# A change to a kernel

A Trainium2 kernel in Tile. Each change is traced through the code before it is run; then its result is given, and at the end why.

## The inputs

From the reference program:

~~~python
D_MODEL = 1024
BATCH = 1
SEQ = 256
DEPTH = 1
CONV_CH = 512
CONV_KERNEL = 31
ATTN_HEADS = 4
ATTN_HEAD_DIM = 64
ATTN_V_DIM = 2 * ATTN_HEAD_DIM
ATTN_WIDTH = ATTN_HEADS * ATTN_V_DIM
MIX_WIDTH = CONV_CH + ATTN_WIDTH
IN_COLS = 2 * CONV_CH + 3 * ATTN_WIDTH
N_EXPERTS = 32
TOP_K = 4
D_FF = D_MODEL
SWIGLU_LIMIT = 7.0
SWIGLU_ALPHA = 1.702
Q_BLOCK = 128
ROW_BLOCK = 256
N_MOD = 6
EPS = 1e-5
kernel_name = "hymba_conformer_diffattn_moe_adaln"
_drawn_inputs = setup_inputs
def setup_inputs(seed: int = 0) -> dict:
    key = jax.random.key(seed)
    ks = jax.random.split(key, 24)
    L, D, E = DEPTH, D_MODEL, N_EXPERTS
    n = lambda k, shape, s: jax.random.normal(k, shape, jnp.float32) * s
    return {
        "x": n(ks[0], (BATCH, SEQ, D), 1.0),
        "c": n(ks[1], (BATCH, D), 1.0),
        "w_ada": n(ks[2], (L, D, N_MOD * D), 0.5 * D ** -0.5),
        "b_ada": n(ks[3], (L, N_MOD * D), 0.02),
        "norm1_g": 1.0 + n(ks[4], (L, D), 0.02),
        "w_in": n(ks[5], (L, D, IN_COLS), D ** -0.5),
        "q_norm_g": 1.0 + n(ks[6], (L, ATTN_HEAD_DIM), 0.02),
        "k_norm_g": 1.0 + n(ks[7], (L, ATTN_HEAD_DIM), 0.02),
        "lambda_q1": n(ks[8], (L, ATTN_HEAD_DIM), 0.1),
        "lambda_k1": n(ks[9], (L, ATTN_HEAD_DIM), 0.1),
        "lambda_q2": n(ks[10], (L, ATTN_HEAD_DIM), 0.1),
        "lambda_k2": n(ks[11], (L, ATTN_HEAD_DIM), 0.1),
        "subln_g": 1.0 + n(ks[12], (L, ATTN_V_DIM), 0.02),
        "conv_w": n(ks[13], (L, CONV_KERNEL, CONV_CH), CONV_KERNEL ** -0.5),
        "conv_b": n(ks[14], (L, CONV_CH), 0.02),
        "conv_ln_g": 1.0 + n(ks[15], (L, CONV_CH), 0.02),
        "conv_ln_b": n(ks[16], (L, CONV_CH), 0.02),
        "w_out": n(ks[17], (L, MIX_WIDTH, D), MIX_WIDTH ** -0.5),
        "norm2_g": 1.0 + n(ks[18], (L, D), 0.02),
        "w_router": n(ks[19], (L, D, E), D ** -0.5),
        "b_router": n(ks[20], (L, E), 0.01),
        "w_gate_up": n(ks[21], (L, E, D, 2 * D_FF), D ** -0.5),
        "b_gate_up": n(ks[22], (L, E, 2 * D_FF), 0.02),
        "w_down": n(ks[23], (L, E, D_FF, D), D_FF ** -0.5),
        "b_down": n(jax.random.fold_in(key, 99), (L, E, D), 0.02),
    }
def setup_inputs(seed=0):
    import zlib
    import numpy as np
    out = dict(_drawn_inputs(seed))
    spreads = {}
    factors = {'norm1_g': 6.111,
     'q_norm_g': 8.0,
     'k_norm_g': 8.0,
     'lambda_q1': 3.524,
     'lambda_k1': 8.0,
     'lambda_q2': 8.0,
     'subln_g': 7.83,
     'conv_b': 8.0,
     'conv_ln_g': 8.0,
     'conv_ln_b': 8.0,
     'norm2_g': 3.878,
     'b_router': 4.593,
     'b_gate_up': 8.0,
     'b_down': 8.0}
    for name, (base, spread) in spreads.items():
        noise = np.random.default_rng([zlib.crc32(name.encode()), seed]).standard_normal(out[name].shape)
        drawn = base * np.exp(spread * noise) if base else spread * noise
        out[name] = __import__('jax').numpy.asarray(drawn.astype(out[name].dtype))
    for name, factor in factors.items():
        out[name] = (out[name] * factor).astype(out[name].dtype)
    return out
~~~

## The kernel

This version passes the check below.

~~~python
import concourse.bass as bass
import concourse.tile as tile
from concourse import mybir
F32 = mybir.dt.float32
BF = mybir.dt.bfloat16
I32 = mybir.dt.int32
AF = mybir.ActivationFunctionType
OP = mybir.AluOpType
AX = mybir.AxisListType
ET = mybir.EngineType
PSUM = bass.MemoryType.PSUM
T = 256
NT = 2
KD = 8
NE = 32
EPS = 1e-5
LAM0 = 0.2
SLOPES = [2.0 ** (-2 * (h + 1)) for h in range(4)]
PC = {}
_n = 0
for _name, _w in (("c", 8), ("n1", 8), ("n2", 8), ("bada", 48), ("cw", 124), ("cb", 4), ("lg", 4), ("lb", 4),
                  ("qg", 1), ("kg", 1), ("sg", 1), ("lam", 256), ("br", 32), ("wr", 256)):
    PC[_name] = (_n, _n + _w)
    _n += _w
NPAR = _n
def hybrid_layer(tc, xT_d, par_d, ada_d, win_d, wout_d, bgu_d, bdn_d, wgu_d, wdn_d, out_d):
    nc = tc.nc
    V, A, G, TE = nc.vector, nc.scalar, nc.gpsimd, nc.tensor
    opened = []
    def pool(**kw):
        p = tc.tile_pool(reuse_waits="tile", **kw)
        r = p.__enter__()
        opened.append((r, p))
        return r
    def close(r):
        i = [j for j, (a, _) in enumerate(opened) if a is r][0]
        opened.pop(i)[1].__exit__(None, None, None)
    cp = pool(name="keep", bufs=1, side="left")
    ringA = pool(name="ringA", bufs=12, side="left")
    mid = pool(name="mid", bufs=1, side="left")
    early = pool(name="early", bufs=1, side="right")
    xT = cp.tile([128, KD, T], F32, name="xT")
    nc.sync.dma_start(xT, xT_d)
    par = mid.tile([128, NPAR], F32, name="par")
    nc.sync.dma_start(par, par_d)
    def pc(name, i=None, j=None):
        a, b = PC[name]
        if i is None:
            return par[:, a:b]
        return par[:, a + i:a + (i + 1 if j is None else j)]
    def chunk(src, pl=None):
        t = (pl or ringA).tile([128, 2048], F32, name="w")
        nc.sync.dma_start(t, src)
        return t
    ADA, WI, WO = {}, {}, {}
    def load_ada(s, q):
        ADA[s, q] = chunk(ada_d[4 * s + q])
    for q in range(4):
        load_ada(1, q)
        load_ada(0, q)
        WI[0, q] = chunk(win_d[q])
    for w in range(3):
        for c in range(2):
            WI[1 + w, c] = chunk(win_d[4 + 2 * w + c])
    bgu = early.tile([NE, 2048], F32, name="s8")
    nc.sync.dma_start(bgu, bgu_d)
    MODS = [(s, q) for s in (4, 3, 2, 5) for q in range(4)]
    for s, q in MODS:
        load_ada(s, q)
    for i in range(2):
        WO[i] = [chunk(wout_d[i, c]) for c in range(2)]
    dgrid = mid.tile([128, 128], I32, name="dgrid")
    G.iota(dgrid, pattern=[[1, 128]], base=0, channel_multiplier=-1)
    iota = cp.tile([128, 64], F32, name="iota")
    G.iota(iota, pattern=[[1, 64]], base=1, channel_multiplier=0, allow_small_or_imprecise_dtypes=True)
    dist = early.tile([128, NT, T], F32, name="dist")
    G.iota(dist, pattern=[[-128, NT], [1, T]], base=0, channel_multiplier=-1,
           allow_small_or_imprecise_dtypes=True)
    identf = cp.tile([128, 128], F32, name="identf")
    V.tensor_scalar(identf, dgrid, 0.0, None, op0=OP.is_equal)
    onesf = mid.tile([128, 2], F32, name="onesf")
    V.memset(onesf, 1.0)
    def rms_scale(ss, n, width, tag, E=V):
        m = mid.tile([128, width], F32, name="rm" + tag)
        E.tensor_scalar(m, ss, 1.0 / n, EPS, op0=OP.mult, op1=OP.add)
        r = (cp if tag == "2" else mid).tile([128, width], F32, name="rr" + tag)
        t = mid.tile([128, width], I32, name="rsi" + tag)
        u = mid.tile([128, width], F32, name="rsu" + tag)
        E.tensor_scalar(t, m.bitcast(I32), -0.5, 1597463007.0, op0=OP.mult, op1=OP.add)
        y = t.bitcast(F32)
        if E is G:
            E.tensor_scalar(m, m, -0.5, None, op0=OP.mult)
        for i in range(3):
            E.tensor_tensor(u, y, y, OP.mult)
            o = r if i == 2 else y
            if E is G:
                E.tensor_tensor(u, u, m, OP.mult)
                E.tensor_scalar(u, u, 1.5, None, op0=OP.add)
                E.tensor_tensor(o, u, y, OP.mult)
            else:
                E.scalar_tensor_tensor(u, u, -0.5, m, op0=OP.mult, op1=OP.mult)
                E.scalar_tensor_tensor(o, u, 1.5, y, op0=OP.add, op1=OP.mult)
        return r
    ps_a = pool(name="ps_a", bufs=1, space=PSUM, side="left")
    cs = mid.tile([128, KD], F32, name="cs")
    A.activation(cs, pc("c"), AF.Sigmoid)
    V.tensor_mul(cs, cs, pc("c"))
    cst = mid.tile([128, KD, 32], F32, name="cst")
    V.memset(cst, 0.0)
    V.tensor_copy(cst[:, :, 0], cs)
    modT = cp.tile([128, 6, KD], F32, name="modT")
    PART = {}
    def mod_a(s, q):
        ga = ps_a.tile([128, 256], F32, name="ga")
        for i in range(2):
            for j in range(4):
                k = 4 * i + j
                TE.matmul(ga[32 * j:32 * j + 32], cst[:, k, :], ADA[s, q][:, k * 256:k * 256 + 256],
                          start=i == 0, stop=i == 1)
        PART[s, q] = part = early.tile([128, 256], F32, name="part", bufs=2)
        A.activation(part, ga, AF.Copy)
    def mod_b(s, q):
        pm = ps_a.tile([128, 2], F32, name="sm")
        part = PART.pop((s, q))
        for k in range(2):
            TE.matmul(pm[:, k:k + 1], part[:, k * 128:k * 128 + 128], onesf[:, 0:1], start=True, stop=True)
        V.tensor_add(modT[:, s, 2 * q:2 * q + 2], pm, pc("bada", 8 * s + 2 * q, 8 * s + 2 * q + 2))
    def spread(ps, r):
        for t in range(NT):
            TE.transpose(ps[:, t * 128:t * 128 + 128], r[:, t:t + 1].to_broadcast([128, 128]), identf)
    order = tc.manual_schedule(engines={ET.PE})
    order.__enter__()
    hT = early.tile([128, KD, T], F32, name="hT")
    sq1 = early.tile([128, KD, T], F32, name="qz")
    for q in range(4):
        A.activation(sq1[:, 2 * q:2 * q + 2], xT[:, 2 * q:2 * q + 2], AF.Square)
    sqs = early.tile([128, T], F32, name="sqs")
    V.tensor_reduce(sqs, sq1.rearrange("p k t -> p t k"), axis=AX.X, op=OP.add)
    ss1 = ps_a.tile([128, 2], F32, name="sm")
    for t in range(NT):
        TE.matmul(ss1[:, t:t + 1], sqs[:, t * 128:t * 128 + 128], onesf[:, 0:1], start=True, stop=True)
    r1 = rms_scale(ss1, 1024, NT, "1")
    ps_c = pool(name="ps_c", bufs=1, space=PSUM, side="right")
    pcv = [ps_c.tile([128, 2, T], F32, name=f"cv{j}") for j in range(4)]
    mod_a(1, 0)
    mod_b(1, 0)
    rb1 = ps_c.tile([128, T], F32, name="rb")
    spread(rb1, r1)
    a1 = mid.tile([128, KD], F32, name="a1")
    for q in range(4):
        V.tensor_mul(hT[:, 2 * q:2 * q + 2], xT[:, 2 * q:2 * q + 2], rb1[:, None, :].to_broadcast([128, 2, T]))
    def scale1(q):
        ks = slice(2 * q, 2 * q + 2)
        V.scalar_tensor_tensor(a1[:, ks], modT[:, 1, ks], 1.0, pc("n1", 2 * q, 2 * q + 2), op0=OP.add, op1=OP.mult)
    def make_h(q):
        for k in range(2 * q, 2 * q + 2):
            if k % 2:
                A.activation(hT[:, k], hT[:, k], AF.Identity, scale=a1[:, k:k + 1], bias=modT[:, 0, k:k + 1])
            else:
                V.tensor_scalar(hT[:, k], hT[:, k], a1[:, k:k + 1], modT[:, 0, k:k + 1],
                                op0=OP.mult, op1=OP.add)
    scale1(0)
    mod_a(0, 0)
    mod_b(0, 0)
    make_h(0)
    def conv_in(q, j, g):
        for kk in range(2):
            k = 2 * q + kk
            o = kk * 1024 + g * 512 + j * 128
            TE.matmul(pcv[j][:, g], WI[0, q][:, o:o + 128], hT[:, k], start=k == 0 and g == 0,
                      stop=k == KD - 1, skip_group_check=True)
    pad = early.tile([128, 4, T + 30], F32, name="pad")
    V.memset(pad[:, :, 0:15], 0.0)
    V.memset(pad[:, :, 15 + T:], 0.0)
    for q in range(4):
        for j in range(4):
            for g in range(2):
                conv_in(q, j, g)
                if q < 3:
                    if (j, g) == (1, 0):
                        mod_a(1, q + 1)
                    elif (j, g) == (2, 0):
                        mod_b(1, q + 1)
                        scale1(q + 1)
                        mod_a(0, q + 1)
                    elif (j, g) == (3, 0):
                        mod_b(0, q + 1)
                        make_h(q + 1)
            if q == 3:
                sg = early.tile([128, T], F32, name="sg", bufs=2)
                A.activation(sg, pcv[j][:, 1], AF.Sigmoid)
                V.tensor_mul(pad[:, j, 15:15 + T], pcv[j][:, 0], sg)
    identb = mid.tile([128, 128], BF, name="identb")
    V.tensor_scalar(identb, dgrid, 0.0, None, op0=OP.is_equal)
    before = mid.tile([128, 128], BF, name="before")
    V.tensor_scalar(before, dgrid, 0.0, None, op0=OP.is_gt)
    onesb = mid.tile([128, 128], BF, name="onesb")
    V.memset(onesb, 1.0)
    mean512 = early.tile([128, 128], F32, name="mean512")
    V.memset(mean512, 1.0 / 512)
    ehot = cp.tile([96, NE], BF, name="ehot")
    eh = early.tile([96, 3, NE], F32, name="eh")
    for i in range(3):
        V.tensor_scalar(eh[:, i], dgrid[:96, :NE], -32.0 * i, None, op0=OP.is_equal)
    V.tensor_add(eh[:, 0], eh[:, 0], eh[:, 1])
    V.tensor_add(ehot, eh[:, 0], eh[:, 2])
    A.activation(dist, dist, AF.Abs)
    alibi = early.tile([128, 4, NT, T], BF, name="alibi")
    for h in range(4):
        A.activation(alibi[:, h], dist, AF.Copy, scale=-SLOPES[h])
    lam = mid.tile([128, 2], F32, name="lam")
    lp = early.tile([128, 2, 64], F32, name="lp")
    for i in range(2):
        V.tensor_mul(lp[:, i], pc("lam", 128 * i, 128 * i + 64), pc("lam", 128 * i + 64, 128 * i + 128))
    V.tensor_reduce(lam, lp, axis=AX.X, op=OP.add)
    gq8 = mid.tile([128, 1], F32, name="gq8")
    V.tensor_scalar(gq8, pc("qg"), 0.125, None, op0=OP.mult)
    sg8 = mid.tile([128, 1], F32, name="sg8")
    V.tensor_scalar(sg8, pc("sg"), 1.0 - LAM0, None, op0=OP.mult)
    qz = early.tile([128, 2, 4, T], F32, name="qz")
    V.memset(qz, 0.0)
    acc = early.tile([128, 4, T], F32, name="acc")
    close(ps_c)
    A.activation(lam, lam, AF.Exp)
    nlam = mid.tile([128, 1], F32, name="nlam")
    V.tensor_sub(nlam, lam[:, 1:2], lam[:, 0:1])
    V.tensor_scalar(nlam, nlam, -LAM0, None, op0=OP.add)
    b3 = cp.tile([96, 2048], BF, name="b3")
    G.tensor_copy(b3[0:32], bgu)
    G.tensor_tensor(bgu, bgu, b3[0:32], OP.subtract)
    b3m = early.tile([NE, 2048], BF, name="osb")
    G.tensor_copy(b3m, bgu)
    G.tensor_copy(b3[32:64], b3m)
    G.tensor_tensor(bgu, bgu, b3m, OP.subtract)
    G.tensor_copy(b3[64:96], bgu)
    ps_s = pool(name="ps_s", bufs=1, space=PSUM, side="right")
    kT = early.tile([128, 4, T], F32, name="kT")
    vt = early.tile([128, NT, 512], F32, name="vt")
    mixT = mid.tile([128, KD, T], F32, name="mixT")
    pall = early.tile([128, 8, T], F32, name="s8")
    osb = early.tile([128, 8, 128], F32, name="osb")
    sso = mid.tile([128, 8], F32, name="sso")
    PQ, SQ = {}, {}
    def proj(w, t, ks=range(KD)):
        if ks[0] == 0:
            PQ[w, t] = ps_s.tile([128, 512], F32, name="pq", bufs=4)
        for k in ks:
            TE.matmul(PQ[w, t], hT[:, k, t * 128:t * 128 + 128],
                      WI[1 + w, k // 4][:, (k % 4) * 512:(k % 4) * 512 + 512], start=k == 0, stop=k == KD - 1)
    def head_squares(w, t):
        if t == 0:
            SQ[w] = mid.tile([128, NT, 8], F32, name=f"sq{w}")
        sq = early.tile([128, 512], F32, name="sqq", bufs=2)
        A.activation(sq, PQ[w, t], AF.Square)
        V.tensor_reduce(SQ[w][:, t], sq.rearrange("p (g i) -> p g i", i=64), axis=AX.X, op=OP.add)
    def head_norm(w):
        r = rms_scale(SQ[w].rearrange("p a b -> p (a b)"), 64, 16, f"q{w}", G)
        for t in range(NT):
            qn = early.tile([128, 8, 64], F32, name="qn", bufs=2)
            V.tensor_mul(qn, PQ[w, t].rearrange("p (g i) -> p g i", i=64),
                         r[:, 8 * t:8 * t + 8, None].to_broadcast([128, 8, 64]))
            PQ[w, t] = qn
    def head_turn(w, t):
        qn = PQ[w, t]
        tp = ps_s.tile([128, 4, 128], F32, name="pt", bufs=2)
        for h in range(4):
            TE.transpose(tp[:, h], qn[:, 2 * h:2 * h + 2].rearrange("p a b -> p (a b)"), identf)
        ts = slice(t * 128, t * 128 + 128)
        if w == 0:
            A.activation(qz[0:64, 0, :, ts], tp[0:64], AF.Copy, scale=gq8[0:64])
            A.activation(qz[64:128, 1, :, ts], tp[64:128], AF.Copy, scale=gq8[64:128])
        else:
            A.activation(kT[:, :, ts], tp, AF.Copy, scale=pc("kg"))
    def scores(u):
        h, t = divmod(u, 2)
        sp = ps_s.tile([128, 2, T], F32, name="pq", bufs=4)
        for c in range(2):
            TE.matmul(sp[:, c], qz[:, c, h, t * 128:t * 128 + 128], kT[:, h], start=c == 0, stop=False,
                      skip_group_check=True)
        TE.matmul(sp, identb, alibi[:, h, t, None, :].to_broadcast([128, 2, T]), start=False, stop=True,
                  skip_group_check=True)
        nm = early.tile([128, 2], F32, name="nm", bufs=2)
        V.tensor_reduce(nm, sp, axis=AX.X, op=OP.max, negate=True)
        p1 = early.tile([128, T], F32, name="p1", bufs=2)
        sm = early.tile([128, 2], F32, name="smx", bufs=2)
        for c in range(2):
            A.activation(pall[:, u] if c == 0 else p1, sp[:, c], AF.Exp, bias=nm[:, c:c + 1],
                         accum_out=sm[:, c:c + 1])
        V.reciprocal(sm, sm)
        V.tensor_mul(sm[:, 1:2], sm[:, 1:2], nlam)
        V.tensor_scalar(pall[:, u], pall[:, u], sm[:, 0:1], None, op0=OP.mult)
        V.scalar_tensor_tensor(pall[:, u], p1, sm[:, 1:2], pall[:, u], op0=OP.mult, op1=OP.add)
    PT = {}
    def turn_p(u):
        pt = ps_s.tile([128, NT, 128], F32, name="pt", bufs=2)
        for kt in range(NT):
            TE.transpose(pt[:, kt], pall[:, u, kt * 128:kt * 128 + 128], identf)
        PT[u] = early.tile([128, NT, 128], F32, name="pT", bufs=2)
        A.activation(PT[u], pt, AF.Copy)
    def attend(u):
        h = u // 2
        po = ps_s.tile([128, 512], F32, name="pq", bufs=4)[:, 0:128]
        for kt in range(NT):
            TE.matmul(po, PT[u][:, kt], vt[:, kt, h * 128:h * 128 + 128], start=kt == 0, stop=kt == NT - 1)
        V.tensor_copy(osb[:, u], po)
        ot = early.tile([128, 128], F32, name="ot", bufs=2)
        A.activation(ot, po, AF.Square, accum_out=sso[:, u:u + 1])
    todo = list(MODS)
    half_done = []
    def mods(n=1):
        for _ in range(n):
            if half_done:
                mod_b(*half_done.pop())
            elif todo:
                half_done.append(todo.pop(0))
                mod_a(*half_done[0])
    lo, hi = range(4), range(4, 8)
    for t in range(NT):
        proj(0, t)
        head_squares(0, t)
    head_norm(0)
    mods()
    proj(1, 0, lo)
    mods(2)
    proj(1, 0, hi)
    head_squares(1, 0)
    mods(2)
    head_turn(0, 0)
    head_turn(0, 1)
    proj(1, 1, lo)
    mods(2)
    proj(1, 1, hi)
    head_squares(1, 1)
    head_norm(1)
    mods(2)
    proj(2, 0, lo)
    mods(2)
    proj(2, 0, hi)
    A.activation(vt[:, 0], PQ[2, 0], AF.Copy)
    mods(2)
    head_turn(1, 0)
    head_turn(1, 1)
    for u in range(8):
        scores(u)
        if u < 4:
            proj(2, 1, range(2 * u, 2 * u + 2))
            if u == 3:
                A.activation(vt[:, 1], PQ[2, 1], AF.Copy)
        mods(2)
    turn_p(0)
    for u in range(8):
        if u < 7:
            turn_p(u + 1)
        attend(u)
    for j in range(4):
        V.tensor_scalar(acc[:, j], pad[:, j, 0:T], pc("cw", 31 * j), pc("cb", j), op0=OP.mult, op1=OP.add)
        for i in range(1, 31):
            V.scalar_tensor_tensor(acc[:, j], pad[:, j, i:i + T], pc("cw", 31 * j + i), acc[:, j],
                                   op0=OP.mult, op1=OP.add)
    mods()
    mu = ps_s.tile([128, T], F32, name="pq", bufs=4)
    for j in range(4):
        TE.matmul(mu, mean512, acc[:, j], start=j == 0, stop=j == 3)
    V.tensor_sub(acc, acc, mu[:, None, :].to_broadcast([128, 4, T]))
    sqc = early.tile([128, 4, T + 30], F32, name="pad")
    A.activation(sqc[:, :, :T], acc, AF.Square)
    ro = rms_scale(sso, 128, 8, "o")
    for u in range(8):
        V.tensor_scalar(osb[:, u], osb[:, u], ro[:, u:u + 1], None, op0=OP.mult)
    mods()
    vs = ps_s.tile([128, 2], F32, name="pq", bufs=4)
    for t in range(NT):
        for j in range(4):
            TE.matmul(vs[:, t:t + 1], sqc[:, j, t * 128:t * 128 + 128], onesf[:, 0:1], start=j == 0, stop=j == 3)
    rv = rms_scale(vs, 512, NT, "c")
    for h in range(4):
        pt = ps_s.tile([128, NT, 128], F32, name="pt", bufs=2)
        for t in range(NT):
            TE.transpose(pt[:, t], osb[:, 2 * h + t], identf)
        A.activation(mixT[:, 4 + h], pt.rearrange("p a b -> p (a b)"), AF.Copy, scale=sg8)
    mods()
    rbc = ps_s.tile([128, T], F32, name="pq", bufs=4)
    spread(rbc, rv)
    V.tensor_mul(acc, acc, rbc[:, None, :].to_broadcast([128, 4, T]))
    for j in range(4):
        A.activation(sqc[:, j, :T], acc[:, j], AF.Sigmoid, scale=pc("lg", j), bias=pc("lb", j))
        V.tensor_scalar(acc[:, j], acc[:, j], pc("lg", j), pc("lb", j), op0=OP.mult, op1=OP.add)
        V.tensor_mul(mixT[:, j], acc[:, j], sqc[:, j, :T])
    mods(16)
    close(ps_s)
    close(early)
    close(ps_a)
    ringB = pool(name="ringB", bufs=7, side="right")
    late = pool(name="late", bufs=1, side="right")
    pattern = [ringA] * 8 + [ringB] * 7 + [ringA] * 4
    counter = [0]
    def wchunk(src):
        pl = pattern[counter[0] % len(pattern)]
        counter[0] += 1
        return chunk(src, pl)
    ps_n = pool(name="ps_n", bufs=1, space=PSUM, side="left")
    ps_o = pool(name="ps_o", bufs=1, space=PSUM, side="right")
    a2 = cp.tile([128, KD], F32, name="a2")
    V.scalar_tensor_tensor(a2, modT[:, 4], 1.0, pc("n2"), op0=OP.add, op1=OP.mult)
    sh2 = modT[:, 3]
    wr = mid.tile([128, KD, NE], F32, name="wr")
    V.tensor_mul(wr, pc("wr").rearrange("p (k e) -> p k e", e=NE), a2[:, :, None].to_broadcast([128, KD, NE]))
    po4 = [ps_o.tile([128, 2, T], F32, name=f"po{i}") for i in range(4)]
    x2 = xT
    xtok = cp.tile([128, NT, 1024], F32, name="xtok")
    ss2 = ps_n.tile([128, 2], F32, name="sm")
    pl = ps_n.tile([128, NT, NE], F32, name="pl")
    S2 = {}
    def out_proj(d, i, first):
        for k in range(4):
            o = (k % 2) * 1024 + d * 128
            TE.matmul(po4[d // 2][:, d % 2], WO[i][k // 2][:, o:o + 128], mixT[:, 4 * i + k],
                      start=first and k == 0 and d % 2 == 0, stop=not first and k == 3, skip_group_check=True)
    def residual(d):
        V.scalar_tensor_tensor(x2[:, d], po4[d // 2][:, d % 2], modT[:, 2, d:d + 1], xT[:, d],
                               op0=OP.mult, op1=OP.add)
        S2[d] = late.tile([128, T], F32, name="s2", bufs=3)
        A.activation(S2[d], x2[:, d], AF.Square)
    def route(d):
        for t in range(NT):
            ts = slice(t * 128, t * 128 + 128)
            TE.matmul(pl[:, t], x2[:, d, ts], wr[:, d], start=d == 0 and t == 0, stop=d == KD - 1,
                      skip_group_check=True)
            TE.matmul(ss2[:, t:t + 1], S2[d][:, ts], onesf[:, 0:1], start=d == 0 and t == 0, stop=d == KD - 1,
                      skip_group_check=True)
    def turn_x(t, q):
        px = ps_n.tile([128, 4, 128], F32, name="px", bufs=2)
        for i in range(4):
            TE.transpose(px[:, i], x2[:, 4 * q + i, t * 128:t * 128 + 128], identf)
        A.activation(xtok[:, t, q * 512:q * 512 + 512], px.rearrange("p a b -> p (a b)"), AF.Copy)
    for d in range(KD):
        out_proj(d, 1, True)
    sb = ps_n.tile([128, NE], F32, name="px", bufs=2)
    for k in range(KD):
        TE.matmul(sb, sh2[:, k:k + 1].to_broadcast([128, 128]), pc("wr", 32 * k, 32 * k + 32),
                  start=k == 0, stop=k == KD - 1)
    rbias = mid.tile([128, NE], F32, name="rbias")
    V.tensor_add(rbias, sb, pc("br"))
    for d in range(KD):
        out_proj(d, 0, False)
        residual(d)
        if d > 0:
            route(d - 1)
        if d in (5, 7):
            turn_x((d - 5) // 2, 0)
    route(KD - 1)
    for t in range(NT):
        turn_x(t, 1)
    close(ps_o)
    r2 = rms_scale(ss2, 1024, NT, "2")
    L = mid.tile([128, NT, NE], F32, name="L")
    m8 = mid.tile([128, NT, 8], F32, name="m8")
    mk = mid.tile([128, NT, NE], F32, name="mk")
    eq = mid.tile([128, NT, NE], F32, name="eq")
    need = mid.tile([128, NT], F32, name="need")
    cum = mid.tile([128, NT, NE], F32, name="cum")
    ge = cp.tile([128, NT, NE], F32, name="ge")
    nmx = mid.tile([128, NT], F32, name="nmx")
    gs = mid.tile([128, NT], F32, name="gs")
    mkb = mid.tile([128, NT, NE], BF, name="mkb")
    for t in range(NT):
        V.scalar_tensor_tensor(L[:, t], pl[:, t], r2[:, t:t + 1], rbias, op0=OP.mult, op1=OP.add)
    for t in range(NT):
        V.max(m8[:, t], L[:, t])
    fourth = m8[:, :, 3:4].to_broadcast([128, NT, NE])
    V.tensor_tensor(eq, L, fourth, OP.is_equal)
    V.tensor_tensor(mk, L, fourth, OP.is_gt)
    V.tensor_reduce(need, mk, axis=AX.X, op=OP.add, negate=True)
    for t in range(NT):
        V.tensor_tensor_scan(cum[:, t], eq[:, t], eq[:, t], 0.0, op0=OP.add, op1=OP.max)
    V.tensor_scalar(need, need, 4.0, None, op0=OP.add)
    for t in range(NT):
        V.scalar_tensor_tensor(eq[:, t], cum[:, t], need[:, t:t + 1], eq[:, t], op0=OP.is_le, op1=OP.mult)
    V.tensor_add(mkb, mk, eq)
    pp = ps_n.tile([128, 3, NE], F32, name="px", bufs=2)
    TE.matmul(pp[:, 0], before, mkb[:, 0], start=True, stop=True)
    TE.matmul(pp[:, 1], onesb, mkb[:, 0], start=True, stop=False)
    TE.matmul(pp[:, 1], before, mkb[:, 1], start=False, stop=True)
    TE.matmul(pp[:, 2], onesb, mkb[:, 0], start=True, stop=False)
    TE.matmul(pp[:, 2], onesb, mkb[:, 1], start=False, stop=True)
    V.tensor_add(mk, mk, eq)
    pos = cp.tile([128, NT, NE], F32, name="pos")
    V.scalar_tensor_tensor(pos, pp[:, 0:2], 1.0, mk, op0=OP.add, op1=OP.mult)
    cnt = cp.tile([1, NE + 2], I32, name="cnt")
    XG, S, O, PP = {}, {}, {}, {}
    def affine(dst, src, k):
        if k % 2:
            A.activation(dst, src, AF.Identity, scale=a2[:, k:k + 1], bias=sh2[:, k:k + 1])
        else:
            V.tensor_scalar(dst, src, a2[:, k:k + 1], sh2[:, k:k + 1], op0=OP.mult, op1=OP.add)
    def hots(p, name, weight):
        hot = wk.tile([128, NT, 2, 64], F32, name=name)
        for t in range(NT):
            for i in range(2):
                e = 2 * p + i
                V.tensor_scalar(hot[:, t, i], iota, pos[:, t, e:e + 1], weight(t, e), op0=OP.is_equal, op1=OP.mult)
        return hot.rearrange("p a b c -> p a (b c)")
    def prep_hot(p):
        PP[p] = hots(p, "hot", lambda t, e: r2[:, t:t + 1])
        XG[p] = wk.tile([128, KD, 128], F32, name="xg", bufs=2)
    def prep_gather(p, q, tag="misc"):
        px = ps_e.tile([128, 4, 128], F32, name=tag)
        for i in range(4):
            k = 4 * q + i
            for t in range(NT):
                TE.matmul(px[:, i], xtok[:, t, k * 128:k * 128 + 128], PP[p][:, t], start=t == 0, stop=t == NT - 1)
        for i in range(4):
            affine(XG[p][:, 4 * q + i], px[:, i], 4 * q + i)
    def prep_s(p):
        hot = hots(p, "hotg", lambda t, e: ge[:, t, e:e + 1])
        px = ps_e.tile([128, NT, 128], F32, name="misc")
        for t in range(NT):
            TE.transpose(px[:, t], hot[:, t], identf)
        S[p] = wk.tile([128, NT, 128], F32, name="s", bufs=2)
        A.activation(S[p], px, AF.Copy)
    def scatter(p):
        for d in range(KD):
            TE.matmul(Y[d // 2][:, d % 2], O[p][:, d * 128:d * 128 + 128], S[p].rearrange("p a b -> p (a b)"),
                      start=False, stop=False, skip_group_check=True)
    def gate_up(e, xg, W, g):
        P = ps_e.tile([128, 512], F32, name=("pg", "pu")[g])
        for k in range(KD):
            for n in range(2):
                o = (k % 2) * 1024 + n * 512
                TE.matmul(P[64 * n:64 * n + 64], xg[:, k], W[k // 2][:, o:o + 512], start=k == 0, stop=False)
        for n in range(2):
            o = g * 1024 + n * 512
            TE.matmul(P[64 * n:64 * n + 64], ehot[:, e:e + 1].to_broadcast([96, 64]), b3[:, o:o + 512],
                      start=False, stop=True)
        return P
    def act_g(P, sg=None):
        gp = wk.tile([128, 512], F32, name="gp")
        V.tensor_scalar(gp, P, 7.0, None, op0=OP.min)
        if sg is None:
            sg = wk.tile([128, 512], F32, name="sg")
        A.activation(sg, gp, AF.Sigmoid, scale=1.702)
        V.tensor_mul(sg, gp, sg)
        return sg
    def act_u(P, sg):
        y = wk.tile([128, 512], F32, name="gp")
        V.tensor_scalar(y, P, -7.0, 7.0, op0=OP.max, op1=OP.min)
        V.scalar_tensor_tensor(y, y, 1.0, sg, op0=OP.add, op1=OP.mult)
        return y
    def turn(y, yT=None):
        px = ps_e.tile([128, 4, 128], F32, name="misc")
        for j in range(4):
            TE.transpose(px[:, j], y[:, j * 128:j * 128 + 128], identf)
        if yT is None:
            yT = wk.tile([128, 4, 128], F32, name="yT")
        A.activation(yT, px, AF.Copy)
        return yT
    def down(yT, W):
        P = ps_e.tile([128, 512], F32, name="pd")
        for f in range(8):
            for n in range(2):
                o = (f % 2) * 1024 + n * 512
                half, j = divmod(f, 4)
                TE.matmul(P[64 * n:64 * n + 64], yT[:, j, half * 64:half * 64 + 64], W[f // 2][:, o:o + 512],
                          start=f == 0, stop=f == 7)
        return P
    def extra_gate(e, b, W):
        hot = more1.rearrange("p (a b c) -> p a b c", a=2, b=NT)
        for t in range(NT):
            V.tensor_scalar(hot[:, 0, t], iota, 64.0 * b, pos[:, t, e:e + 1], op0=OP.add, op1=OP.is_equal)
        for t in range(NT):
            V.tensor_scalar(hot[:, 1, t], hot[:, 0, t], r2[:, t:t + 1], None, op0=OP.mult)
        px = ps_e.tile([128, KD, 64], F32, name="misc")
        for k in range(KD):
            for t in range(NT):
                TE.matmul(px[:, k], xtok[:, t, k * 128:k * 128 + 128], hot[:, 1, t], start=t == 0,
                          stop=t == NT - 1)
        xg = more2.rearrange("p (k s) -> p k s", k=KD)
        for k in range(KD):
            affine(xg[:, k], px[:, k], k)
        for t in range(NT):
            V.tensor_scalar(hot[:, 0, t], hot[:, 0, t], ge[:, t, e:e + 1], None, op0=OP.mult)
        act_g(gate_up(e, xg, W, 0), more3)
    def extra_up(e, W):
        hot = more1.rearrange("p (a b c) -> p a b c", a=2, b=NT)
        y = act_u(gate_up(e, more2.rearrange("p (k s) -> p k s", k=KD), W, 1), more3)
        px = ps_e.tile([128, NT, 128], F32, name="misc")
        for t in range(NT):
            TE.transpose(px[0:64, t], hot[:, 0, t], identf)
        A.activation(more1[0:64].rearrange("p (a b) -> p a b", a=NT), px[0:64], AF.Copy)
        turn(y, more2.rearrange("p (a b) -> p a b", a=4))
    def extra_down(W):
        P = down(more2.rearrange("p (a b) -> p a b", a=4), W)
        for h in range(2):
            V.tensor_copy(more2[0:64], P[64 * h:64 * h + 64])
            for d in range(4 * h, 4 * h + 4):
                TE.matmul(Y[d // 2][:, d % 2], more2[0:64, (d % 4) * 128:(d % 4) * 128 + 128], more1[0:64],
                          start=False, stop=False, skip_group_check=True)
    def extra(e, b, W):
        extra_gate(e, b, W[0:4])
        extra_up(e, W[4:8])
        extra_down(W[8:12])
    def count(i, engines=(ET.PE, ET.Activation, ET.DVE)):
        return nc.values_load(cnt[0:1, i:i + 1], engines=engines, min_val=0, max_val=T,
                              skip_runtime_bounds_check_because="a count of tokens")
    def expert_weights(e):
        return ([wchunk(wgu_d[e, c // 4, c % 4]) for c in range(8)]
                + [wchunk(wdn_d[e, c]) for c in range(4)])
    V.tensor_copy(cnt[:, :NE], pp[0:1, 2])
    most = mid.tile([1, 1], F32, name="most")
    V.tensor_reduce(most, pp[0:1, 2], axis=AX.X, op=OP.max)
    V.tensor_copy(cnt[:, NE:NE + 1], most)
    V.tensor_scalar(nmx, m8[:, :, 0], -1.0, None, op0=OP.mult)
    for t in range(NT):
        A.activation(ge[:, t], L[:, t], AF.Exp, bias=nmx[:, t:t + 1])
    V.tensor_mul(ge, ge, mk)
    V.tensor_reduce(gs, ge, axis=AX.X, op=OP.add)
    V.reciprocal(gs, gs)
    V.tensor_mul(ge, ge, gs[:, :, None].to_broadcast([128, NT, NE]))
    close(late)
    close(ps_n)
    close(mid)
    wk = pool(name="work", bufs=1, side="left")
    ps_y = pool(name="ps_y", bufs=1, space=PSUM, side="left")
    ps_e = pool(name="ps_e", bufs=1, space=PSUM, side="right")
    more1 = wk.tile([128, 256], F32, name="more1")
    more2 = wk.tile([128, 512], F32, name="more2")
    more3 = wk.tile([128, 512], F32, name="more3")
    Y = [ps_y.tile([128, 2, T], F32, name=f"y{i}") for i in range(4)]
    with tc.high_priority():
        prep_hot(0)
    prep_gather(0, 0)
    prep_gather(0, 1, "pd")
    zero = wk.tile([128, 512], BF, name="zero")
    V.memset(zero, 0.0)
    for e in range(NE):
        p, i = divmod(e, 2)
        W = expert_weights(e)
        xg = XG[p][:, :, 64 * i:64 * i + 64]
        sg = act_g(gate_up(e, xg, W[0:4], 0))
        n = count(e)
        if e == 0:
            for j in range(4):
                TE.matmul(Y[j].rearrange("p a b -> p (a b)"), zero[:, 0:128], zero, start=True, stop=False,
                          skip_group_check=True)
        with tc.If(n > 64):
            extra_gate(e, 1, W[0:4])
        if i == 0 and p + 1 < NE // 2:
            prep_hot(p + 1)
        y = act_u(gate_up(e, xg, W[4:8], 1), sg)
        if p + 1 < NE // 2:
            prep_gather(p + 1, i)
        yT = turn(y)
        with tc.If(n > 64):
            extra_up(e, W[4:8])
        if i == 0 and p:
            scatter(p - 1)
        if i == 1:
            prep_s(p)
        P = down(yT, W[8:12])
        if i == 0:
            O[p] = wk.tile([128, 1024], F32, name="o")
        for h in range(2):
            dst = O[p][64 * i:64 * i + 64, 512 * h:512 * h + 512]
            if h == 0:
                V.tensor_copy(dst, P[0:64])
            else:
                A.activation(dst, P[64:128], AF.Copy)
        with tc.If(n > 64):
            extra_down(W[8:12])
        if e == 4:
            pg = ps_e.tile([128, T], F32, name="misc")
            for t in range(NT):
                TE.transpose(pg[0:32, t * 128:t * 128 + 128], ge[:, t], identf)
            bdn = wk.tile([NE, 1024], F32, name="hotg")
            nc.gpsimd.dma_start(bdn, bdn_d)
            gT = wk.tile([NE, T], F32, name="s", bufs=2)
            V.tensor_copy(gT, pg[0:32])
            for d in range(KD):
                TE.matmul(Y[d // 2][:, d % 2], bdn[:, d * 128:d * 128 + 128], gT, start=False, stop=False,
                          skip_group_check=True)
    scatter(NE // 2 - 1)
    every = (ET.PE, ET.Activation, ET.DVE, ET.SP)
    most_n = count(NE, every)
    with tc.If(most_n > 128):
        for e in range(NE):
            n = count(e, every)
            with tc.If(n > 128):
                W = expert_weights(e)
                extra(e, 2, W)
                with tc.If(n > 192):
                    extra(e, 3, W)
    for d in range(KD):
        V.scalar_tensor_tensor(x2[:, d], Y[d // 2][:, d % 2], modT[:, 5, d:d + 1], x2[:, d],
                               op0=OP.mult, op1=OP.add)
        if d % 4 == 3:
            nc.sync.dma_start(out_d[:, d - 3:d + 1], x2[:, d - 3:d + 1])
    order.__exit__(None, None, None)
    for r, p in reversed(opened):
        p.__exit__(None, None, None)
def kernel(**inputs):
    import numpy as np
    import concourse.bacc as bacc
    from concourse.bass_utils import run_bass_kernel_spmd
    a = {k: np.asarray(v) for k, v in inputs.items()}
    def cols(v):
        return v.reshape(-1, 128).T
    def rows(v):
        return np.broadcast_to(v.reshape(1, -1), (128, v.size))
    par = np.concatenate([
        cols(a["c"][0]), cols(a["norm1_g"][0]), cols(a["norm2_g"][0]), cols(a["b_ada"][0]),
        a["conv_w"][0].reshape(31, 4, 128).transpose(2, 1, 0).reshape(128, 124),
        cols(a["conv_b"][0]), cols(a["conv_ln_g"][0]), cols(a["conv_ln_b"][0]),
        np.concatenate([a["q_norm_g"][0]] * 2)[:, None], np.concatenate([a["k_norm_g"][0]] * 2)[:, None],
        a["subln_g"][0][:, None],
        rows(np.concatenate([a[f"lambda_{n}"][0] for n in ("q1", "k1", "q2", "k2")])),
        rows(a["b_router"][0]),
        a["w_router"][0].reshape(8, 128, 32).transpose(1, 0, 2).reshape(128, 256)], axis=1)
    w_in = a["w_in"][0]
    win = np.empty((10, 128, 2048), np.float32)
    win[:4] = w_in[:, :1024].reshape(4, 2, 128, 1024).transpose(0, 2, 1, 3).reshape(4, 128, 2048)
    win[4:] = w_in[:, 1024:].reshape(2, 4, 128, 3, 512).transpose(3, 0, 2, 1, 4).reshape(6, 128, 2048)
    arrays = {
        "xT": a["x"][0].reshape(256, 8, 128).transpose(2, 1, 0),
        "par": par,
        "ada": a["w_ada"][0].reshape(8, 128, 24, 256).transpose(2, 1, 0, 3).reshape(24, 128, 2048),
        "win": win,
        "wout": a["w_out"][0].reshape(2, 2, 2, 128, 1024).transpose(0, 1, 3, 2, 4).reshape(2, 2, 128, 2048),
        "bgu": a["b_gate_up"][0],
        "bdn": a["b_down"][0],
        "wgu": a["w_gate_up"][0].reshape(32, 4, 2, 128, 2, 1024).transpose(0, 4, 1, 3, 2, 5)
                                .reshape(32, 2, 4, 128, 2048),
        "wdn": a["w_down"][0].reshape(32, 4, 2, 128, 1024).transpose(0, 1, 3, 2, 4).reshape(32, 4, 128, 2048),
    }
    arrays = {f"in_{k}_dram": np.ascontiguousarray(v) for k, v in arrays.items()}
    nc = bacc.Bacc("TRN2", target_bir_lowering=False, num_devices=1)
    args = [nc.dram_tensor(k, v.shape, mybir.dt.from_np(v.dtype), kind="ExternalInput").ap()
            for k, v in arrays.items()]
    args.append(nc.dram_tensor("out_0_dram", (128, 8, 256), F32, kind="ExternalOutput").ap())
    with tile.TileContext(nc) as tc:
        hybrid_layer(tc, *args)
    r = run_bass_kernel_spmd(nc, [arrays], core_ids=[0])
    got = np.asarray(r.results[0]["out_0_dram"])
    return np.ascontiguousarray(got.transpose(2, 1, 0)).reshape(1, 256, 1024)
~~~

## The check

Each version is built for the chip and then run in the instruction-level simulator with its race detector on. The run must end, and the outputs must be finite and agree with the reference within bounds. A version can fail by a data race, a semaphore race, a deadlock, NaN or inf, wrong values, a read of memory that it has not written, or a refusal by the build. The simulator fills memory that was never written with NaN and refuses most reads of bytes that still belong to an earlier tile. Tile gives a tile its slot at its first write; tiles of one tag take their slots in the order in which the code first writes them, while other ready work may be reordered; a deadlock over slots is found when the kernel is built.

## Change 1, to the kernel above

~~~diff
--- before.py
+++ after.py
@@ -23,7 +23,7 @@
     PC[_name] = (_n, _n + _w)
     _n += _w
 NPAR = _n
-def hybrid_layer(tc, xT_d, par_d, ada_d, win_d, wout_d, bgu_d, bdn_d, wgu_d, wdn_d, out_d):
+def hybrid_layer(tc, xT_d, par_d, ada_d, gat_d, win_d, wout_d, bgu_d, bdn_d, wgu_d, wdn_d, out_d):
     nc = tc.nc
     V, A, G, TE = nc.vector, nc.scalar, nc.gpsimd, nc.tensor
     opened = []
@@ -39,10 +39,10 @@
     ringA = pool(name="ringA", bufs=12, side="left")
     mid = pool(name="mid", bufs=1, side="left")
     early = pool(name="early", bufs=1, side="right")
+    par = mid.tile([128, NPAR], F32, name="par")
+    nc.sync.dma_start(par, par_d)
     xT = cp.tile([128, KD, T], F32, name="xT")
     nc.sync.dma_start(xT, xT_d)
-    par = mid.tile([128, NPAR], F32, name="par")
-    nc.sync.dma_start(par, par_d)
     def pc(name, i=None, j=None):
         a, b = PC[name]
         if i is None:
@@ -54,32 +54,37 @@
         return t
     ADA, WI, WO = {}, {}, {}
     def load_ada(s, q):
-        ADA[s, q] = chunk(ada_d[4 * s + q])
+        ADA[s, q] = chunk(gat_d[q] if s == 2 else ada_d[4 * (s - (s > 2)) + q])
+    bgu = early.tile([NE, 2048], F32, name="s8")
     for q in range(4):
         load_ada(1, q)
         load_ada(0, q)
         WI[0, q] = chunk(win_d[q])
+        if q == 0:
+            nc.sync.dma_start(bgu, bgu_d)
     for w in range(3):
         for c in range(2):
             WI[1 + w, c] = chunk(win_d[4 + 2 * w + c])
-    bgu = early.tile([NE, 2048], F32, name="s8")
-    nc.sync.dma_start(bgu, bgu_d)
-    MODS = [(s, q) for s in (4, 3, 2, 5) for q in range(4)]
+    MODS = [(s, q) for s in (4, 3) for q in range(4)]
     for s, q in MODS:
         load_ada(s, q)
-    for i in range(2):
+    for q in range(4):
+        load_ada(2, q)
+    for i in (1, 0):
         WO[i] = [chunk(wout_d[i, c]) for c in range(2)]
     dgrid = mid.tile([128, 128], I32, name="dgrid")
     G.iota(dgrid, pattern=[[1, 128]], base=0, channel_multiplier=-1)
     iota = cp.tile([128, 64], F32, name="iota")
     G.iota(iota, pattern=[[1, 64]], base=1, channel_multiplier=0, allow_small_or_imprecise_dtypes=True)
-    dist = early.tile([128, NT, T], F32, name="dist")
+    dist = early.tile([128, NT, T], F32, name="sqq", bufs=2)
     G.iota(dist, pattern=[[-128, NT], [1, T]], base=0, channel_multiplier=-1,
            allow_small_or_imprecise_dtypes=True)
     identf = cp.tile([128, 128], F32, name="identf")
     V.tensor_scalar(identf, dgrid, 0.0, None, op0=OP.is_equal)
     onesf = mid.tile([128, 2], F32, name="onesf")
     V.memset(onesf, 1.0)
+    zero = mid.tile([128, 512], BF, name="zero")
+    V.memset(zero, 0.0)
     def rms_scale(ss, n, width, tag, E=V):
         m = mid.tile([128, width], F32, name="rm" + tag)
         E.tensor_scalar(m, ss, 1.0 / n, EPS, op0=OP.mult, op1=OP.add)
@@ -125,30 +130,40 @@
         for k in range(2):
             TE.matmul(pm[:, k:k + 1], part[:, k * 128:k * 128 + 128], onesf[:, 0:1], start=True, stop=True)
         V.tensor_add(modT[:, s, 2 * q:2 * q + 2], pm, pc("bada", 8 * s + 2 * q, 8 * s + 2 * q + 2))
+    def gate_section(s):
+        for q in range(4):
+            for i in range(2):
+                w = ADA[s, q][:, i * 1024:i * 1024 + 1024]
+                V.scalar_tensor_tensor(w, w, 1.0, crow, op0=OP.mult, op1=OP.mult,
+                                       accum_out=modT[:, s, 2 * q + i:2 * q + i + 1])
+        V.tensor_add(modT[:, s], modT[:, s], pc("bada", 8 * s, 8 * s + 8))
     def spread(ps, r):
         for t in range(NT):
             TE.transpose(ps[:, t * 128:t * 128 + 128], r[:, t:t + 1].to_broadcast([128, 128]), identf)
     order = tc.manual_schedule(engines={ET.PE})
     order.__enter__()
+    warm = ps_a.tile([128, 512], F32, name="ga")
+    for i in range(16):
+        TE.matmul(warm, zero[:, 0:128], zero, start=True, stop=True)
     hT = early.tile([128, KD, T], F32, name="hT")
     sq1 = early.tile([128, KD, T], F32, name="qz")
     for q in range(4):
         A.activation(sq1[:, 2 * q:2 * q + 2], xT[:, 2 * q:2 * q + 2], AF.Square)
-    sqs = early.tile([128, T], F32, name="sqs")
-    V.tensor_reduce(sqs, sq1.rearrange("p k t -> p t k"), axis=AX.X, op=OP.add)
     ss1 = ps_a.tile([128, 2], F32, name="sm")
-    for t in range(NT):
-        TE.matmul(ss1[:, t:t + 1], sqs[:, t * 128:t * 128 + 128], onesf[:, 0:1], start=True, stop=True)
+    for k in range(KD):
+        for t in range(NT):
+            TE.matmul(ss1[:, t:t + 1], sq1[:, k, t * 128:t * 128 + 128], onesf[:, 0:1],
+                      start=k == 0 and t == 0, stop=k == KD - 1, skip_group_check=True)
     r1 = rms_scale(ss1, 1024, NT, "1")
     ps_c = pool(name="ps_c", bufs=1, space=PSUM, side="right")
     pcv = [ps_c.tile([128, 2, T], F32, name=f"cv{j}") for j in range(4)]
     mod_a(1, 0)
     mod_b(1, 0)
+    mod_a(0, 0)
     rb1 = ps_c.tile([128, T], F32, name="rb")
     spread(rb1, r1)
+    mod_b(0, 0)
     a1 = mid.tile([128, KD], F32, name="a1")
-    for q in range(4):
-        V.tensor_mul(hT[:, 2 * q:2 * q + 2], xT[:, 2 * q:2 * q + 2], rb1[:, None, :].to_broadcast([128, 2, T]))
     def scale1(q):
         ks = slice(2 * q, 2 * q + 2)
         V.scalar_tensor_tensor(a1[:, ks], modT[:, 1, ks], 1.0, pc("n1", 2 * q, 2 * q + 2), op0=OP.add, op1=OP.mult)
@@ -160,9 +175,10 @@
                 V.tensor_scalar(hT[:, k], hT[:, k], a1[:, k:k + 1], modT[:, 0, k:k + 1],
                                 op0=OP.mult, op1=OP.add)
     scale1(0)
-    mod_a(0, 0)
-    mod_b(0, 0)
-    make_h(0)
+    for q in range(4):
+        V.tensor_mul(hT[:, 2 * q:2 * q + 2], xT[:, 2 * q:2 * q + 2], rb1[:, None, :].to_broadcast([128, 2, T]))
+        if q == 0:
+            make_h(0)
     def conv_in(q, j, g):
         for kk in range(2):
             k = 2 * q + kk
@@ -190,6 +206,20 @@
                 sg = early.tile([128, T], F32, name="sg", bufs=2)
                 A.activation(sg, pcv[j][:, 1], AF.Sigmoid)
                 V.tensor_mul(pad[:, j, 15:15 + T], pcv[j][:, 0], sg)
+    b3 = cp.tile([96, 2048], BF, name="b3")
+    G.tensor_copy(b3[0:32], bgu)
+    G.tensor_tensor(bgu, bgu, b3[0:32], OP.subtract)
+    b3m = early.tile([NE, 2048], BF, name="osb")
+    G.tensor_copy(b3m, bgu)
+    G.tensor_copy(b3[32:64], b3m)
+    G.tensor_tensor(bgu, bgu, b3m, OP.subtract)
+    G.tensor_copy(b3[64:96], bgu)
+    crow = cp.tile([128, 1024], F32, name="crow")
+    pcr = ps_c.tile([128, 512], F32, name="cr")
+    for k in range(KD):
+        TE.transpose(pcr[:, (k % 4) * 128:(k % 4) * 128 + 128], cs[:, k:k + 1].to_broadcast([128, 128]), identf)
+        if k % 4 == 3:
+            A.activation(crow[:, (k - 3) * 128:(k + 1) * 128], pcr, AF.Copy)
     identb = mid.tile([128, 128], BF, name="identb")
     V.tensor_scalar(identb, dgrid, 0.0, None, op0=OP.is_equal)
     before = mid.tile([128, 128], BF, name="before")
@@ -218,21 +248,13 @@
     sg8 = mid.tile([128, 1], F32, name="sg8")
     V.tensor_scalar(sg8, pc("sg"), 1.0 - LAM0, None, op0=OP.mult)
     qz = early.tile([128, 2, 4, T], F32, name="qz")
-    V.memset(qz, 0.0)
+    G.memset(qz, 0.0)
     acc = early.tile([128, 4, T], F32, name="acc")
     close(ps_c)
     A.activation(lam, lam, AF.Exp)
     nlam = mid.tile([128, 1], F32, name="nlam")
     V.tensor_sub(nlam, lam[:, 1:2], lam[:, 0:1])
     V.tensor_scalar(nlam, nlam, -LAM0, None, op0=OP.add)
-    b3 = cp.tile([96, 2048], BF, name="b3")
-    G.tensor_copy(b3[0:32], bgu)
-    G.tensor_tensor(bgu, bgu, b3[0:32], OP.subtract)
-    b3m = early.tile([NE, 2048], BF, name="osb")
-    G.tensor_copy(b3m, bgu)
-    G.tensor_copy(b3[32:64], b3m)
-    G.tensor_tensor(bgu, bgu, b3m, OP.subtract)
-    G.tensor_copy(b3[64:96], bgu)
     ps_s = pool(name="ps_s", bufs=1, space=PSUM, side="right")
     kT = early.tile([128, 4, T], F32, name="kT")
     vt = early.tile([128, NT, 512], F32, name="vt")
@@ -254,7 +276,7 @@
         A.activation(sq, PQ[w, t], AF.Square)
         V.tensor_reduce(SQ[w][:, t], sq.rearrange("p (g i) -> p g i", i=64), axis=AX.X, op=OP.add)
     def head_norm(w):
-        r = rms_scale(SQ[w].rearrange("p a b -> p (a b)"), 64, 16, f"q{w}", G)
+        r = rms_scale(SQ[w].rearrange("p a b -> p (a b)"), 64, 16, f"q{w}")
         for t in range(NT):
             qn = early.tile([128, 8, 64], F32, name="qn", bufs=2)
             V.tensor_mul(qn, PQ[w, t].rearrange("p (g i) -> p g i", i=64),
@@ -281,7 +303,7 @@
                   skip_group_check=True)
         nm = early.tile([128, 2], F32, name="nm", bufs=2)
         V.tensor_reduce(nm, sp, axis=AX.X, op=OP.max, negate=True)
-        p1 = early.tile([128, T], F32, name="p1", bufs=2)
+        p1 = early.tile([128, T], F32, name="sg", bufs=2)
         sm = early.tile([128, 2], F32, name="smx", bufs=2)
         for c in range(2):
             A.activation(pall[:, u] if c == 0 else p1, sp[:, c], AF.Exp, bias=nm[:, c:c + 1],
@@ -314,6 +336,24 @@
             elif todo:
                 half_done.append(todo.pop(0))
                 mod_a(*half_done[0])
+    def tap(j, i):
+        return pad[:, j, i:i + T], pc("cw", 31 * j + i)
+    for i in range(31):
+        x, w = tap(3, i)
+        if i == 0:
+            G.tensor_scalar(acc[:, 3], x, w, pc("cb", 3), op0=OP.mult, op1=OP.add)
+        else:
+            prod = early.tile([128, T], F32, name="prod", bufs=2)
+            G.tensor_scalar(prod, x, w, None, op0=OP.mult)
+            G.tensor_tensor(acc[:, 3], acc[:, 3], prod, OP.add)
+    def conv_taps():
+        for j in range(3):
+            for i in range(31):
+                x, w = tap(j, i)
+                if i == 0:
+                    V.tensor_scalar(acc[:, j], x, w, pc("cb", j), op0=OP.mult, op1=OP.add)
+                else:
+                    V.scalar_tensor_tensor(acc[:, j], x, w, acc[:, j], op0=OP.mult, op1=OP.add)
     lo, hi = range(4), range(4, 8)
     for t in range(NT):
         proj(0, t)
@@ -352,11 +392,7 @@
         if u < 7:
             turn_p(u + 1)
         attend(u)
-    for j in range(4):
-        V.tensor_scalar(acc[:, j], pad[:, j, 0:T], pc("cw", 31 * j), pc("cb", j), op0=OP.mult, op1=OP.add)
-        for i in range(1, 31):
-            V.scalar_tensor_tensor(acc[:, j], pad[:, j, i:i + T], pc("cw", 31 * j + i), acc[:, j],
-                                   op0=OP.mult, op1=OP.add)
+    conv_taps()
     mods()
     mu = ps_s.tile([128, T], F32, name="pq", bufs=4)
     for j in range(4):
@@ -386,7 +422,7 @@
         A.activation(sqc[:, j, :T], acc[:, j], AF.Sigmoid, scale=pc("lg", j), bias=pc("lb", j))
         V.tensor_scalar(acc[:, j], acc[:, j], pc("lg", j), pc("lb", j), op0=OP.mult, op1=OP.add)
         V.tensor_mul(mixT[:, j], acc[:, j], sqc[:, j, :T])
-    mods(16)
+    gate_section(2)
     close(ps_s)
     close(early)
     close(ps_a)
@@ -635,6 +671,9 @@
     for e in range(NE):
         p, i = divmod(e, 2)
         W = expert_weights(e)
+        if e == 0:
+            for q in range(4):
+                ADA[5, q] = wchunk(gat_d[4 + q])
         xg = XG[p][:, :, 64 * i:64 * i + 64]
         sg = act_g(gate_up(e, xg, W[0:4], 0))
         n = count(e)
@@ -667,6 +706,8 @@
                 A.activation(dst, P[64:128], AF.Copy)
         with tc.If(n > 64):
             extra_down(W[8:12])
+        if e == 0:
+            gate_section(5)
         if e == 4:
             pg = ps_e.tile([128, T], F32, name="misc")
             for t in range(NT):
@@ -722,7 +763,12 @@
     arrays = {
         "xT": a["x"][0].reshape(256, 8, 128).transpose(2, 1, 0),
         "par": par,
-        "ada": a["w_ada"][0].reshape(8, 128, 24, 256).transpose(2, 1, 0, 3).reshape(24, 128, 2048),
+        "ada": np.concatenate([
+            a["w_ada"][0][:, s * 1024:(s + 1) * 1024].reshape(8, 128, 4, 256).transpose(2, 1, 0, 3)
+            .reshape(4, 128, 2048) for s in (0, 1, 3, 4)]),
+        "gat": np.concatenate([
+            a["w_ada"][0][:, s * 1024:(s + 1) * 1024].T.reshape(4, 2, 128, 1024).transpose(0, 2, 1, 3)
+            .reshape(4, 128, 2048) for s in (2, 5)]),
         "win": win,
         "wout": a["w_out"][0].reshape(2, 2, 2, 128, 1024).transpose(0, 1, 3, 2, 4).reshape(2, 2, 128, 2048),
         "bgu": a["b_gate_up"][0],
~~~

### Trace

1. The hunks in order.
- Signature: adds `gat_d`, fed by a new `gat` array. `ada` shrinks to 16 chunks.
- Loads: `par` is loaded before `xT`, `load_ada` is re-indexed, `bgu` moves earlier, `MODS` keeps sections 4 and 3, and section 2 and `WO` order change.
- `dist` takes tag `sqq`; `zero` is added in `mid`.
- `gate_section` writes `modT` through `accum_out`. `warm` uses bank tag `ga`.
- `sqs` is removed and `ss1` accumulates over `k`. The first modulations are reordered.
- The `b3` block moves up. `crow` (pool `cp`) and `pcr` (pool `ps_c`, tag `cr`) are new.
- `qz` memset moves to GpSimd. `head_norm` moves to V. `p1` takes tag `sg`.
- Conv channel group 3 goes to GpSimd with `prod`; groups 0 to 2 go to `conv_taps`.
- `gate_section(2)` replaces `mods(16)`. Section 5 loads and reduces at `e == 0`.

2. Do the indices match the host arrays? `4 * (s - (s > 2)) + q` gives s=0: 0..3, s=1: 4..7, s=3: 8..11, s=4: 12..15, which is the order (0, 1, 3, 4). `gat_d[q]` is section 2 and `gat_d[4 + q]` is section 5. Chunk q holds two blocks of 128 output columns, each with 1024 inputs in its row. `w * crow` summed gives column `2 * q + i`, the layout of `modT[:, s]`. The indices close.

3. Does `crow` hold c·sigmoid(c) in input order? Transposing broadcast `cs[:, k]` gives a row block of 128 inputs at `(k % 4) * 128`; copies at k=3 and k=7 write 0..511 and 512..1023. All 1024 elements are written before `gate_section(2)`.

4. PSUM banks. `ps_a` has `ga` and `sm`, 2 banks. `ps_c` has `cv0..cv3`, `rb`, `cr`, 6 banks. The total is 8 of 8. `warm` is 2048 bytes, one bank. It is never read, and the next `ga` writer follows on PE in order. It fits exactly.

5. Can `ss1` lose a partial sum? Only k=0, t=0 has `start`. It clears the bits of the bank in all written quadrants; t=1, k=0 then overwrites where its bit is clear, as the Trainium skill's PSUM page states, and k=1..7 add. Each column gets 8 terms. No loss.

6. Reused tags. `sqq` has 2 slots of 2048 bytes: `dist`, then sq(0,0), then sq(0,1) waiting for `dist`, whose last readers are the alibi activations. Those do not depend on sq(0,1). `sg` holds two [128, 256] tiles, then `p1`. `s8` and `osb` keep the order `bgu` then `pall`, and `b3m` then `osb`. No cycle.

7. GpSimd operands: `acc[:, 3]`, `prod`, `pad` and `par` are all SBUF; `qz` too. No PSUM operand reaches GpSimd. `acc[:, 3]` receives tap 0 and then 30 products. `sqc` takes `pad`'s slot only after its readers on both engines finish.

8. Ring order. ringA gets 12+6+8+4+4 = 34 chunks. Tiles 26..29 are `ADA[2, q]`, released by `gate_section(2)`, which precedes every expert load that needs their slots. At e=0 the counters 0..11 are `W`; 12..14 go to ringB and 15 to ringA for section 5. These are released after `gate_section(5)`, which needs only `crow` and its chunks. No circular wait appears.

9. Space, early phase, in bytes per partition. `cp`: xT 8192, iota 256, identf 512, modT 192, ehot 64, b3 4096, rr2 32, a2 32, xtok 8192, ge 256, pos 256, cnt 160, crow 4096, in all 26336. ringA: 12 * 8192 = 98304. `mid`, with `mixT` 8192, `par` 3040 and `zero` 1024, comes to 18432. `early` comes to 68576 with `prod` 2048. The sum is 211648, against 224 − 16 = 208 KiB = 212992 as the Trainium skill's SBUF page gives it. That leaves 1344.

10. Does the expert phase also hold `crow`? `cp` stays open to the end, and `mid`, `early` and `late` are closed.
- Work pool: more1 1024, more2 2048, more3 2048, zero 1024, hot 1024, hotg 4096 (set by `bdn`), xg 2 * 4096 = 8192, s 2 * 1024 = 2048, gp 2048, sg 2048, yT 2048, o 4096. The sum is 31744.
- ringB: 7 * 8192 = 57344.
- Total: 26336 + 98304 + 31744 + 57344 = 213728.
That is 736 above 212992. Without `crow` it was 209632, which fits.

11. Could something offset the excess? `zero = wk.tile(...)` is untouched: the hunks around it keep an offset of 36 lines, so the work pool still carries its own 1024 bytes next to the new one in `mid`. The new `mid` copy is gone by then, and the ring sizes are unchanged. Padding can only raise the total. The excess stands.

12. Weighing. Data flow, bank use, accumulation and slot order close. The expert phase asks for 736 bytes more than the usable partition, on every schedule and before any run. The forecast is a build refusal for lack of SBUF space, with the doubt resting on the exact usable limit, which the skill gives as about 208 KiB.

Verdict before the run: the build refuses it (chance of passing: 14 in 100).

### Result

The version was refused by the build.

~~~text
ValueError: Not enough space for pool "work" with 31 kb per partition, max_allocated=0 in MemoryType.SB. There was 30.125 kb per partition left
  Pool allocated at kernel.py:32
  line 786, in kernel: hybrid_layer(tc, *args)
  line 740, in hybrid_layer: p.__exit__(None, None, None)
~~~

## Trying a fix

Steps 10 and 11 found this fault. The message's 31 kb for "work" is step 10's 31744 bytes; its 30.125 kb left is 30848, so 896 bytes are missing, not 736. `crow` in `cp` set it off. Sharing tag `o` removes the 1024 bytes that `zero` takes.

~~~diff
--- before.py
+++ after.py
@@ -667,5 +667,5 @@
     prep_gather(0, 0)
     prep_gather(0, 1, "pd")
-    zero = wk.tile([128, 512], BF, name="zero")
+    zero = wk.tile([128, 512], BF, name="o")
     V.memset(zero, 0.0)
     for e in range(NE):
~~~

The pool then asks for 30720 bytes and 128 stay free. `zero` is written before `O[0]`, and its last readers, the opening matmuls into `Y`, stand before `down` in PE order, so the wait of `O[0]` closes no cycle. The refusal came before any run, so a fault in the moved GpSimd work, in `accum_out` or in the values could still show. Steps 2 to 8, traced again, turn up none, which leaves passing likely. Chance of passing: 81 in 100.

The patched version passed the check.

The run confirms that the work pool now fits and that `zero` and `O[0]` can share tag `o`; the patched version was not run on a chip. The patch cures the fault and loses no overlap, since PE order already put the reads of `zero` before `down`. The forecast's "Steps 2 to 8, traced again, turn up none" passes over step 8's slip: `gate_section(5)` also reads `par`. Shrinking ringB is an untested alternative.

## Why change 1 failed

A pool must fit beside every pool still open when it is placed, each tag counted at its largest tile times its `bufs`; the message applies this rule when the kernel is built. Before the change `keep` was 4096 bytes smaller, so the same work pool fitted. Closing `mid` returns its own `zero`, but takes nothing off `wk`, which has a separate one.

On a chip. The build refuses this version, so no program exists and nothing reaches a chip.

The trace in hindsight. The forecast was right. Step 10 decided it by adding up the expert phase with the shared tags at their largest; its sum for the work pool is the one the build reports.

False in step 12: "736 bytes more than the usable partition". Step 10's "736 above 212992" is correct arithmetic, but 212992 need not be the exact limit, as the Trainium skill's "≈208 KiB" allows. The true shortfall is 160 bytes more, which the printed code does not explain.

False in step 8: `gate_section(5)` "needs only `crow` and its chunks". It also reads `pc("bada", 8 * s, 8 * s + 8)`, that is `par`, after `close(mid)`. Where a later tile overlaps `par`, Tile makes its first write wait for that last use. The patched version keeps the late read and passed, so this closed no cycle over slots.

The early-phase sum of 211648 in step 9 holds as arithmetic, but its "leaves 1344" rests on the same approximate limit.

To carry over. When a change adds a tile to a pool that stays open to the end, add up every later phase in bytes, with each shared tag at its largest tile times its `bufs`, and treat the skill's usable SBUF size as approximate.
